# A change to a kernel

A Trainium2 kernel in raw Bass. Each change is traced through the code before it is run; then its result is given, and at the end why.

## The inputs

From the reference program:

~~~python
D_MODEL = 1024
BATCH = 1
SEQ = 1024
DEPTH = 1
DEC_BATCH = 1
DEC_SEQ = 64
PAST_LEN = 256
CHUNK = 64
N_META = 16
EPS = 1e-6
MLA_HEADS = 8
Q_LORA_RANK = 256
KV_LORA_RANK = 128
QK_NOPE_DIM = 64
ROPE_DIM = 32
V_HEAD_DIM = 64
ROPE_THETA = 10000.0
MLA_WIDTH = MLA_HEADS * V_HEAD_DIM
SM_SCALE = (QK_NOPE_DIM + ROPE_DIM) ** -0.5
Q_BLOCK = 128
HG_HEADS = 4
HG_KEY_DIM = 128
HG_VAL_DIM = 128
HG_KEY_WIDTH = HG_HEADS * HG_KEY_DIM
HG_WIDTH = HG_HEADS * HG_VAL_DIM
HG_BLOCK = 16
MIX_WIDTH = MLA_WIDTH + HG_WIDTH
IN_SPLITS = (Q_LORA_RANK, KV_LORA_RANK, ROPE_DIM, HG_KEY_WIDTH, HG_KEY_WIDTH, HG_WIDTH, HG_WIDTH)
IN_WIDTH = sum(IN_SPLITS)
N_GROUPS = 4
EXPERTS_PER_GROUP = 4
N_EXPERTS = N_GROUPS * EXPERTS_PER_GROUP
TOP_K = 2
EXPERT_FF = 256
kernel_name = 'hymba_mla_hgrn2_hmoe_stream'
~~~

The reference program's inputs, by name, type and shape:

~~~text
x_prompt: float32 [1, 1024, 1024]
x_sample: float32 [1, 64, 1024]
cache_ckv: float32 [1, 1, 256, 128]
cache_krope: float32 [1, 1, 256, 32]
state_hgrn: float32 [1, 1, 4, 128, 128]
meta_tokens: float32 [16, 1024]
attn_norm: float32 [1, 1024]
w_in: float32 [1, 1024, 2464]
q_norm: float32 [1, 256]
kv_norm: float32 [1, 128]
w_uq: float32 [1, 256, 8, 96]
w_uk: float32 [1, 128, 8, 64]
w_uv: float32 [1, 128, 8, 64]
hg_lb_logits: float32 [2, 512]
hg_gnorm: float32 [1, 128]
w_o: float32 [1, 1024, 1024]
ffn_norm: float32 [1, 1024]
w_router_group: float32 [1, 1024, 4]
b_router_group: float32 [1, 4]
w_router_expert: float32 [1, 1024, 16]
b_router_expert: float32 [1, 16]
w1: float32 [1, 16, 1024, 256]
w3: float32 [1, 16, 1024, 256]
w2: float32 [1, 16, 256, 1024]
final_norm: float32 [1024]
~~~

## The kernel

This version passes the check below. Parts that the changes do not touch are left out, as marked.

~~~python
from contextlib import ExitStack
import concourse.bass as bass
from concourse import mybir
F32 = mybir.dt.float32
F32R = mybir.dt.float32r
I32 = mybir.dt.int32
BF16 = mybir.dt.bfloat16
ALU = mybir.AluOpType
ACT = mybir.ActivationFunctionType
AX = mybir.AxisListType
P = 128
D = 1024
KC = D // P
NT = 9
LAST = 8
SAMPLE, META = 64, 16
ROWS = [P] * 8 + [SAMPLE + META]
T = 8 * P + SAMPLE + META
# ... lines 19 to 29 left out
NG, EG, NE, FF = 4, 4, 16, 256
PAST = 256
KB = NT + PAST // P
MOE_ROWS = [P] * 8 + [SAMPLE]
SLOT_TILES = (2 * sum(MOE_ROWS) - NE) // P + NE
SLOTS = SLOT_TILES * P
# ... lines 36 to 38 left out
Z_STAGE = 6
# ... lines 40 to 49 left out
C_VALID = C_IOTA + SLOT_TILES
C_TOK = C_VALID + NT
C_HALF = C_TOK + NT
C_END = C_HALF + NT * 4
# ... lines 54 to 84 left out
def hybrid_layer(nc, x_prompt, x_sample, cache_ckv, cache_krope, state_hgrn, meta_tokens, attn_norm, w_in, q_norm,
# ... lines 86 to 90 left out
    parts_floats = KC * T + 2 * KC * 512
    with nc.sbuf_tensor("arena", [P, arena_floats], F32) as arena:
        pass
    below_floats = arena_floats - 2 * parts_floats
    below = ctx.enter_context(nc.sbuf_tensor("below", [P, below_floats], F32))
    high = ctx.enter_context(nc.sbuf_tensor("high", [P, parts_floats], F32R))
    low = ctx.enter_context(nc.sbuf_tensor("low", [P, parts_floats], F32R))
    ps = ctx.enter_context(nc.psum_tensor("ps", [P, 8, 512], F32))
    class Region:
        def __init__(self, base, of=arena, floats=arena_floats):
            self.at, self.of, self.floats = base, of, floats
        def take(self, *dims):
            n = 1
            for d in dims:
                n *= d
            a = self.of[:, self.at:self.at + n]
            self.at += n
            assert self.at <= self.floats, self.at
            if len(dims) == 2:
                a = a.rearrange("p (a b) -> p a b", a=dims[0])
            if len(dims) == 3:
                a = a.rearrange("p (a b c) -> p a b c", a=dims[0], b=dims[1])
            return a
    def sem(name):
        return ctx.enter_context(nc.semaphore(name))
    keep = Region(0)
    tab = keep.take(C_END)
# ... lines 118 to 143 left out
    hi, lo = Region(0, high, parts_floats), Region(0, low, parts_floats)
    x_hi, x_lo = hi.take(KC, T), lo.take(KC, T)
    lead_at = hi.at + KC * 512
    w_hi, w_lo = ([q.take(KC, 512) for _ in range(2)] for q in (hi, lo))
    r = Region(below_floats + lead_at)
    xs = r.take(2, D)
    x_junk = r.take(D)
    assert r.at <= below_floats + parts_floats
    r = Region(below_floats + parts_floats + lead_at)
    x_row = r.take(X_RING, D)
    assert r.at <= arena_floats
    r = Region(hg_base)
# ... lines 156 to 163 left out
    assert r.at <= z_base
    r = Region(z_base)
# ... lines 166 to 168 left out
    hn_row = r.take(D)
    assert r.at <= keep.at
    r = Region(keep.at)
# ... lines 172 to 179 left out
    k_t = r.take(MH, T + PAST)
# ... lines 181 to 184 left out
    wo = r.take(KC, D)
# ... lines 186 to 188 left out
    fn_b = r.take(D)
# ... lines 190 to 192 left out
    p_base = r.at
    p_rows = r.take(3, D)
    p_t = r.take(2, 4, P)
    p_end = r.at
# ... lines 197 to 200 left out
    h_base = r.at
    h_row = r.take(2, D)
    h_stat = r.take(2, 2)
    r = Region(p_base)
    ckv_t = r.take(T + PAST)
    wuk = r.take(MH * NOPE)
    wuv = r.take(MH * VD)
    cache = r.take(2, CR + RD)
    m8 = r.take(P)
    assert r.at <= p_end
    r = Region(hg_base)
# ... lines 212 to 218 stand in the diff
    w2_in = r.take(2, D)
    r = Region(r.at)
    spread = Region(r.at)
    is_tile = spread.take(2 * NT, SLOT_TILES)
    spread.at = (spread.at + 1) // 2 * 2
    tok_at = spread.take(2 * NT, SLOT_TILES).bitcast(BF16)
    pos_at = spread.take(2 * NT, P // 2).bitcast(BF16)
    at_least = spread.take(2 * NT, SLOT_TILES)
# ... lines 227 to 232 stand in the diff
    y_row = r.take(2, D)
    assert spread.at <= r.at <= below_floats
    hi, lo = Region(0, high, parts_floats), Region(0, low, parts_floats)
    (w13_hi, w13_lo), (w2_hi, w2_lo) = ([[q.take(*dims) for _ in range(2)] for q in (hi, lo)]
# ... lines 237 to 257 stand in the diff
        eng.drain().then_inc(phase_end, 1)
        eng.wait_ge(phase_end, 4 * (n + 1))
    s_tab = sem("s_tab")
    s_tab0 = sem("s_tab0")
# ... lines 262 to 285 left out
    for g, (kind, _, _) in enumerate(GROUPS):
# ... lines 287 to 290 left out
    Z_FIRST = [next(n for n, z in enumerate(Z_OUT) if z[1] == g) for g in range(len(GROUPS))] + [len(Z_OUT)]
    ZN = T // 3
    Z_RING = 6
    Z_SLOT = {}
    for n, z in enumerate(Z_OUT):
# ... lines 296 to 381 left out
    held = None
    for st in STEPS:
        if st[0] == "score" and st[2] >= 2:
            held = st
            continue
        STEPS_ACT.append(st)
        if st[0] == "attn" and held:
            STEPS_ACT.append(held)
            held = None
# ... lines 391 to 443 left out
    s_h1st = sem("s_h1st")
# ... lines 445 to 469 left out
    def evacuate(eng, who, st):
        kind, i, hd = st
        t = ORDER[i] if i < NT else 0
        R = ROWS[t]
        cp = (lambda o, a: eng.activation(o, a, ACT.Copy)) if who == "act" else eng.tensor_copy
        keys = [k for k in (st + (g,) for g in range(2)) if k in PT_GROUP]
        for key in keys:
# ... lines 477 to 483 left out
            if kind == "kb":
# ... lines 485 to 488 left out
                cp(k_t[64:96, :, c:c + n], src[64:96, 3, 0:n].unsqueeze(1).to_broadcast([32, MH, n])).then_inc(rel, 1)
# ... lines 490 to 495 left out
            elif kind in ("wot", "hnt"):
                if kind == "wot":
                    eng.wait_ge(s_kv_out, 16 * 6)
                dst = mix_t if kind == "wot" else hn_t
                cp(dst[:, 4 * half:4 * half + 4, 0:R], src[:, :, 0:R]).then_inc(rel, 1)
            else:
# ... lines 502 to 506 left out
                else:
# ... lines 508 to 510 left out
                    if len(full) < len(bl):
                        ins = cp(p_t[0:SAMPLE, ip % 2, len(full), 0:R], src[0:SAMPLE, len(full), 0:R])
                    ins.then_inc(rel, 1)
    def attention_loads(sp):
# ... lines 515 to 532 left out
        for slot in range(Z_STAGE):
            sp.wait_ge(s_stage[slot], 16 * len(range(slot, len(Z_SLOT), Z_STAGE)))
# ... lines 535 to 543 left out
        sp.dma_start(br_b[:, 0:NG], b_router_group[0:1, :].to_broadcast([P, NG])).then_inc(s_br, 16)
        sp.dma_start(br_b[:, NG:], b_router_expert[0:1, :].to_broadcast([P, NE])).then_inc(s_br, 16)
        sp.dma_start(fn_b, ffn_norm[0:1, :].to_broadcast([P, D])).then_inc(s_fn, 16)
        load_fq(1)
        sp.wait_ge(s_kv_out, 16 * 6)
        def load_residual(i):
            t = ORDER[i]
            if t < 8:
                sp.dma_start(h_row[:, i % 2, :], x_prompt[0, t * P:(t + 1) * P, :]).then_inc(s_xres[i % 2], 32)
            else:
                sp.dma_start(h_row[0:SAMPLE, i % 2, :], x_sample[0]).then_inc(s_xres[i % 2], 16)
# ... lines 555 to 560 stand in the diff
        load_fq(2)
        for i in range(NT):
            t, R = ORDER[i], ROWS[ORDER[i]]
            if i + 2 < NT:
# ... lines 565 to 570 left out
            sp.dma_start(h1_dram[t * P:t * P + R, :], h_row[0:R, i % 2, :]).then_inc(s_h1st, 16)
            sp.wait_ge(s_hn, i + 1)
            sp.dma_start(hn_dram[t * P:t * P + R, :], hn_row[0:R, :]).then_inc(s_hnst, 16)
            if i + 2 < NT:
                sp.wait_ge(s_h1st, 16 * (i + 1))
# ... lines 576 to 579 left out
    def attention_pool(pool, rsqrt_mean):
        pool.memset(fc[:, :, SAMPLE + META:P], 1.0).then_inc(s_pad, 1)
        pool.memset(qc[:, :, SAMPLE + META:P], 0.0).then_inc(s_pad, 1)
        for st in STEPS:
            kind, i, _ = st
            if st == ("score", 0, 0):
                pool.wait_ge(s_wr, 32)
                pool.wait_ge(s_fnc, 16)
                pool.tensor_tensor(wr, wr, fn_c.unsqueeze(2).to_broadcast([P, KC, NG + NE]), ALU.mult).then_inc(s_wrn, 1)
# ... lines 589 to 591 left out
            if kind == "sq":
                R = ROWS[ORDER[i]]
                rsqrt_mean(h_stat[0:R, i % 2, 1:2], h_stat[0:R, i % 2, 0:1], D, s_hsq, s_hrs, i + 1)
    def attention_act(act):
        for st in STEPS_ACT:
# ... lines 597 to 601 left out
            if st in S_JOB:
# ... lines 603 to 612 left out
                if kind == "ho":
# ... lines 614 to 619 left out
                    for hh in range(HH):
                        ins = act.activation(o_sq[0:R, hh, :], o_row[0:R, hh, :], ACT.Square,
# ... lines 622 to 834 left out
    def rotate(dve, link, tm, x1, x2, cos, sin, o1, o2, done):
# ... lines 836 to 840 left out
        dve.tensor_tensor(o2, tm[2], tm[3], ALU.add).then_inc(done, 1)
    def latents_dve(dve, link):
# ... lines 843 to 846 left out
        dve.tensor_tensor(cq, cq, qn_b.unsqueeze(1).to_broadcast([P, NT, QR]), ALU.mult).then_inc(s_zn, 1)
        link(dve.tensor_tensor(ck, ck, z_sq[:, 1, :].unsqueeze(2).to_broadcast([P, NT, CR]), ALU.mult))
        dve.tensor_tensor(ck, ck, kvn_b.unsqueeze(1).to_broadcast([P, NT, CR]), ALU.mult).then_inc(s_zn, 1)
# ... lines 850 to 854 left out
    def attention_dve(dve, link):
# ... lines 856 to 864 left out
        for st in STEPS:
# ... lines 866 to 915 left out
            if st in S_JOB:
# ... lines 917 to 940 left out
                if kind == "vm":
                    dve.wait_ge(s_sps2, k + 1)
                    dve.tensor_tensor(v_meta, ps[:, bank, :], tab[:, C_BD:C_BD + HW], ALU.mult).then_inc(rel, 1)
                if kind == "kn" and i == 0 and hd == 2:
                    pt_wait_done(dve, ("kb", LAST, 0, 0))
                    dve.tensor_copy(m8.rearrange("p (h m) -> p h m", h=MH),
                                    ckv_t[:, MCOL:MCOL + META].unsqueeze(1).to_broadcast([P, MH, META])
                                    ).then_inc(s_m8, 1)
                if kind == "q":
                    s_wait_read(dve, st)
                    sm3 = [a[0:R, t, :].unsqueeze(1).to_broadcast([R, MH, 16]) for a in (c3, s3)]
                    q1, q2 = q_row[0:R, :, NOPE:NOPE + 16], q_row[0:R, :, NOPE + 16:QD]
                    rope(q1, q2, sm3[0], sm3[1], q1, q2, MH, R, s_qrope)
                if kind == "score":
                    a = i * MH + hd
                    w = main_width(t)
                    if hd == 0:
# ... lines 958 to 963 left out
                        if t == LAST:
                            link(dve.memset(meta_row[0:SAMPLE], NEG))
                        dve.tensor_reduce(sm_stat[0:R, 1, :], meta_row[0:R], AX.X, ALU.max)
                    dve.wait_ge(s_sps2, k + 1)
                    S = ps[:, bank:bank + 2, :].rearrange("p a b -> p (a b)")
                    if t == LAST:
                        link(dve.memset(S[SAMPLE:R, 0:w], NEG))
                    else:
                        link(dve.memset(S[0:64, w - 64:w], NEG))
                    link(dve.tensor_reduce(sm_stat[0:R, 0, hd:hd + 1], S[0:R, 0:w], AX.X, ALU.max))
                    dve.tensor_scalar(nbias[0:R, i % 2, hd:hd + 1], sm_stat[0:R, 0, hd:hd + 1],
                                      sm_stat[0:R, 1, hd:hd + 1], -SCALE, ALU.max, ALU.mult).then_inc(s_nb, 1)
                if kind == "wo":
                    dve.wait_ge(s_sps2, k + 1)
                    dve.wait_ge(s_xres[i % 2], 32 * (i // 2 + 1))
                    w = D // WO_PARTS
                    part = h_row[0:R, i % 2, hd * w:(hd + 1) * w]
                    dve.tensor_tensor(part, part, ps[0:R, bank, 0:w], ALU.add).then_inc(rel, 1)
                if kind == "rt":
# ... lines 983 to 985 left out
                    dve.scalar_tensor_tensor(out=logits[0:R, t, :], in0=ps[0:R, bank, 0:NG + NE],
                                             scalar=h_stat[0:R, i % 2, 1:2], in1=br_b[0:R, :], op0=ALU.mult,
                                             op1=ALU.add).then_inc(rel, 1)
            if kind == "mpv":
                mrow = meta_row[0:R]
                dve.wait_ge(s_nb, (i + 1) * MH)
                dve.scalar_tensor_tensor(out=pm_row[0:R], in0=mrow, scalar=SCALE,
                                         in1=nbias[0:R, i % 2, :].unsqueeze(2).to_broadcast([R, MH, META]),
                                         op0=ALU.mult, op1=ALU.add).then_inc(s_dm, 1)
                dve.wait_ge(s_pm, i + 1)
                s_wait_read(dve, ("score", i, MH - 1))
                link(dve.tensor_reduce(sm_stat[0:R, 3, :], pm_row[0:R], AX.X, ALU.add))
                link(dve.tensor_tensor(sm_stat[0:R, 3, :], sm_stat[0:R, 3, :], sm_stat[0:R, 2, :], ALU.add))
# ... lines 999 to 1001 left out
                dve.tensor_tensor(mix_row[0:R, :].rearrange("p (h v) -> p h v", h=MH),
                                  ps[0:R, 6, :].rearrange("p (h v) -> p h v", h=MH),
                                  sm_stat[0:R, 4, :].unsqueeze(2).to_broadcast([R, MH, VD]), ALU.mult
# ... lines 1005 to 1008 left out
                dve.scalar_tensor_tensor(out=hn_row[0:R], in0=h_row[0:R, i % 2, :], scalar=h_stat[0:R, i % 2, 1:2],
                                         in1=fn_b[0:R, :], op0=ALU.mult, op1=ALU.mult).then_inc(s_hn, 1)
    s_rexp_in = sem("s_rexp_in")
# ... lines 1012 to 1018 stand in the diff
    s_onehot = sem("s_onehot")
    s_toki = sem("s_toki")
    s_w13in = [sem(f"s_w13in{i}") for i in range(4)]
# ... lines 1022 to 1027 left out
    s_yst = [sem(f"s_yst{i}") for i in range(2)]
# ... lines 1029 to 1033 left out
    s_mg = sem("s_mg")
    s_mgt = sem("s_mgt")
    s_mga = sem("s_mga")
    s_mgv = sem("s_mgv")
    s_my = sem("s_my")
# ... lines 1039 to 1051 stand in the diff
        return len(range(j, SLOT_TILES, UN))
    def expert_turns(eng, body):
        turns = SLOT_TILES // UN - 1
        assert SLOT_TILES % UN == 0
# ... lines 1056 to 1063 left out
    def is_zero(s):
        return isinstance(s, int) and s == 0
    def chunk(w, c):
        return w[:, 2 * c:2 * c + 2, :]
    def expert(eng, s):
        e = eng.value_load(expert_of[0:1, bass.ds(s, 1)], min_val=0, max_val=NE - 1)
        if is_zero(s):
            return e, None
        return e, e != eng.value_load(expert_of[0:1, bass.ds(s - 1, 1)], min_val=0, max_val=NE - 1)
    def moe_loads(sp):
        sp.wait_ge(s_etab, 1)
        def body(it, j, first, last):
            s = it * UN + j
            e, new = expert(sp, s)
            rows13 = [w[0, bass.ds(e, 1)].rearrange("e (c p) f -> p (e c) f", p=P) for w in (w1, w3)]
            for c in range(WC):
                if not is_zero(s):
                    split = sp.to_reg(WC * (s - 1) + c + 1)
                    if c == 0:
                        sp.wait_ge(s_etab, 1)
                    sp.wait_ge(s_w13lo, split)
# ... lines 1085 to 1122 stand in the diff
        def gather(s):
            if s >= UN:
                pool.wait_ge(s_mx, s - UN + 1)
# ... lines 1126 to 1131 stand in the diff
                if s:
                    pool.wait_ge(s_w2lo, 2 * s + c - 1)
                pool.dma_start(w2_in[:, c], w2[0, bass.ds(e, 1), c * P:(c + 1) * P].rearrange("e p n -> p (e n)"),
                               cond=new).then_inc(s_w2in[c], 16)
# ... lines 1136 to 1138 left out
        for s in range(SLOT_TILES):
            for c in range(2):
                pool.wait_ge(s_w2hi, 2 * s + c + 1)
                pool.tensor_tensor(w2_lo[s % UN][:, c], w2_in[:, c], w2_hi[s % UN][:, c].bitcast(F32),
                                   ALU.subtract).then_inc(s_w2lo, 1)
            if s + 1 < SLOT_TILES:
# ... lines 1145 to 1168 stand in the diff
        def split_weights(s, j):
            for c in range(WC):
                act.wait_ge(s_w13in[c], 32 * (s + 1))
                if c == 0 and not (isinstance(s, int) and s < UN):
# ... lines 1173 to 1181 left out
        def y_half(s, j):
            act.wait_ge(s_my, s + 1)
            return act.activation(y_row[:, j, 0:512], ps[:, 6, :], ACT.Copy).then_inc(s_mya, 1)
        def split_second(s, j):
            if not (isinstance(s, int) and s < UN):
# ... lines 1187 to 1193 left out
        def body(it, j, first, last):
# ... lines 1195 to 1199 left out
            if not start:
                act.wait_ge(s_mg, s)
            act.activation(act_h, ps[:, 3 + j, 0:FF], ACT.Silu).then_inc(s_ms, 1)
# ... lines 1203 to 1214 left out
                split_second(s + 1, (j + 1) % UN)
        expert_turns(act, body)
        free_last(act)
        y_half(SLOT_TILES - 1, (SLOT_TILES - 1) % UN)
# ... lines 1219 to 1228 stand in the diff
        if j == 0:
            if isinstance(it, int) and it < 2:
                return
            n = it - 1
        else:
            n = it
        eng.wait_ge(s_yst[pj], n * 16)
    def free_last(eng):
        s = SLOT_TILES - 1
        eng.wait_ge(s_yst[s % UN], s // UN * 16)
    def moe_pe(pe):
        pe.wait_ge(s_cnt, 1)
        pe.matmul(ps[:, 0, 0:NT * NE], tab[:, C_TRI:C_TRI + P], rt[:, 15, :], start=True, stop=True)
        pe.matmul(ps[:, 1, 0:NT * NE], ones, rt[:, 15, :], start=True, stop=True).then_inc(s_rank, 1)
        pe.matmul(ps[:, 3, 0:P], ones, tab[:, C_TRI:C_TRI + P], start=True, stop=True).then_inc(s_col, 1)
        for k in range(2):
            for t in range(NT):
                n = k * NT + t
                if t == 0:
                    pe.wait_ge(s_onehot, 3 + k)
# ... lines 1249 to 1254 stand in the diff
            pe.matmul(out, x_hi, w_lo, start=False, stop=False)
            return pe.matmul(out, x_lo, w_hi, start=False, stop=stop)
        def turn(s, it, j):
            pe.wait_ge(s_xg[j], 16 * (it + 1))
# ... lines 1259 to 1264 left out
        def down(s, j):
# ... lines 1266 to 1269 left out
            if not is_zero(s):
                pe.wait_ge(s_mya, s)
                pe.wait_ge(s_myv, s)
# ... lines 1273 to 1280 left out
        def body(it, j, first, last):
            s = it * UN + j
            start = first and j == 0
            if not first:
                pe.wait_ge(s_mg, s - UN + 1)
# ... lines 1286 to 1299 left out
            pe.wait_ge(s_mg, s + 1)
# ... lines 1301 to 1303 left out
            for c in range(2):
                ins = pe.transpose(ps[:, 2, c * P:(c + 1) * P], g_row[:, c * P:(c + 1) * P], ident)
            ins.then_inc(s_mgt, 1)
        expert_turns(pe, body)
        down(SLOT_TILES - 1, (SLOT_TILES - 1) % UN)
        end_phase(pe, 2)
    def moe_dve(dve, link):
        row = lambda k: rt[:, k, :]
        v9 = lambda k, n: rt[:, k, 0:NT * n].rearrange("p (t n) -> p t n", t=NT)
        col = lambda k: rt[:, k, 0:NT]
        w4 = tab[:, C_W4:C_W4 + 4].unsqueeze(1).to_broadcast([P, NT, 4])
        def bc(x, n):
            return x.unsqueeze(2).to_broadcast([P, NT, n])
        def first_max(x, m, oh, tmp, tmp1):
            link(dve.tensor_reduce(m, x, AX.X, ALU.max))
            link(dve.tensor_tensor(tmp, x, bc(m, 4), ALU.is_equal))
            link(dve.tensor_tensor(tmp, tmp, w4, ALU.mult))
            link(dve.tensor_reduce(tmp1, tmp, AX.X, ALU.max))
# ... lines 1322 to 1327 left out
        t16 = rt[:, 10, :].rearrange("p (t g j) -> p t g j", t=NT, g=NG)
        link(dve.tensor_tensor(t16, le.rearrange("p t (g j) -> p t g j", g=NG),
                               oh_g.unsqueeze(3).to_broadcast([P, NT, NG, EG]), ALU.mult))
        link(dve.tensor_reduce(sel, t16.rearrange("p t g j -> p t j g"), AX.X, ALU.add))
        first_max(sel, m_1, oh_1, tmp, t1)
        link(dve.scalar_tensor_tensor(out=sel, in0=oh_1, scalar=-3e38, in1=sel, op0=ALU.mult, op1=ALU.add))
        first_max(sel, m_2, oh_2, tmp, t1)
        oh_b = v9(9, 4)
        link(dve.tensor_tensor(oh_g, oh_g, bc(tab[:, C_VALID:C_VALID + NT], 4), ALU.mult))
        link(dve.tensor_tensor(oh_b, oh_1, oh_2, ALU.add))
        def expert_row(k, oh, order="p (t g j) -> p t g j"):
            return dve.tensor_tensor(rt[:, k, :].rearrange(order, t=NT, g=NG),
                                     oh_g.unsqueeze(3).to_broadcast([P, NT, NG, EG]),
                                     oh.unsqueeze(2).to_broadcast([P, NT, NG, EG]), ALU.mult)
        expert_row(15, oh_b, "p (g j t) -> p t g j").then_inc(s_cnt, 1)
        link(dve.tensor_tensor(rt[:, 8, 0:36].rearrange("p (t n) -> p t n", t=NT), lg, bc(m_g, 4), ALU.subtract))
        dve.tensor_tensor(rt[:, 8, 36:45], m_2, m_1, ALU.subtract).then_inc(s_rexp_in, 1)
        expert_row(13, oh_1)
        link(expert_row(14, oh_2))
        dve.wait_ge(s_rexp, 1)
        link(dve.tensor_reduce(t1, rt[:, 8, 0:36].rearrange("p (t n) -> p t n", t=NT), AX.X, ALU.add))
        link(dve.reciprocal(t1, t1))
        link(dve.tensor_scalar(col(11), rt[:, 8, 36:45], 1.0, None, ALU.add))
# ... lines 1351 to 1356 stand in the diff
        incl_t = rt[:, 16, :].rearrange("p (e t) -> p e t", e=NE)
        link(dve.tensor_tensor_scan(rt[:, 16, :], seg,
                                    ps[:, 1, 0:NT * NE], 0.0, ALU.mult, ALU.add))
        count = incl_t[:, :, NT - 1]
        tiles, incl, offs, zero = (rt[:, 17, k * NE:(k + 1) * NE] for k in range(1, 5))
        dve.memset(zero, 0.0)
        over = rt[:, 18, :].rearrange("p (e k) -> p e k", e=NE)
        link(dve.tensor_tensor(over, count.unsqueeze(2).to_broadcast([P, NE, 9]),
                               tab[:, C_THR:C_THR + 9].unsqueeze(1).to_broadcast([P, NE, 9]), ALU.is_gt))
        link(dve.tensor_reduce(tiles, over, AX.X, ALU.add))
        link(dve.tensor_tensor_scan(incl, tiles, zero, 0.0, ALU.add, ALU.add))
        dve.tensor_tensor(places, incl_t.rearrange("p e t -> p t e"),
                          ps[:, 0, 0:NT * NE].rearrange("p (e t) -> p t e", t=NT), ALU.add)
        le_tab = rt[:, 19:23, :].rearrange("p a b -> p (a b)")[:, 0:SLOT_TILES * NE].rearrange(
            "p (s e) -> p s e", s=SLOT_TILES)
        link(dve.tensor_tensor(le_tab, incl.unsqueeze(1).to_broadcast([P, SLOT_TILES, NE]),
                               tab[:, C_IOTA:C_IOTA + SLOT_TILES].unsqueeze(2).to_broadcast([P, SLOT_TILES, NE]),
                               ALU.is_le))
        dve.tensor_tensor(offs, incl, tiles, ALU.subtract)
        link(dve.tensor_reduce(rt[:, 23, 0:SLOT_TILES], le_tab, AX.X, ALU.add))
        link(dve.tensor_scalar(offs, offs, float(P), None, ALU.mult))
        dve.tensor_scalar(expert_of, rt[:, 23, 0:SLOT_TILES], float(NE - 1), None, ALU.min).then_inc(s_etab, 1)
        link(dve.tensor_tensor(places, places, offs.unsqueeze(1).to_broadcast([P, NT, NE]), ALU.add))
        both = rt[:, 13:15, :].rearrange("p k (t e) -> p k t e", t=NT)
# ... lines 1381 to 1387 stand in the diff
        link(dve.tensor_scalar(low_end, slot, 1.0 / P, None, ALU.mult))
        link(dve.tensor_tensor(at_least, wide(low_end), iota, ALU.is_ge))
        link(dve.tensor_reduce(tile, at_least, AX.X, ALU.add))
        link(dve.scalar_tensor_tensor(out=place, in0=tile, scalar=-float(P), in1=slot, op0=ALU.mult, op1=ALU.add))
        link(dve.scalar_tensor_tensor(out=is_tile, in0=iota, scalar=1.0, in1=wide(tile), op0=ALU.add, op1=ALU.is_equal))
        dve.wait_ge(s_col, 1)
        dve.tensor_scalar(tok_at[:, :, SLOT_TILES:2 * SLOT_TILES], is_tile, tab[:, C_TOK:C_TOK + 1], None,
                          ALU.mult).then_inc(s_onehot, 1)
        for k in range(2):
            some = slice(k * NT, (k + 1) * NT)
            if k == 0:
                dve.tensor_tensor(tok_at[:, :, 0:SLOT_TILES].rearrange("p (k t) s -> p k t s", k=2),
                                  is_tile.rearrange("p (k t) s -> p k t s", k=2),
                                  tab[:, C_THR:C_THR + NT].unsqueeze(1).unsqueeze(3)
                                  .to_broadcast([P, 2, NT, SLOT_TILES]), ALU.mult).then_inc(s_onehot, 1)
            dve.tensor_tensor(pos_at[:, some, :], place[:, some].unsqueeze(2).to_broadcast([P, NT, P]),
                              ps[:, 3, 0:P].unsqueeze(1).to_broadcast([P, NT, P]), ALU.is_equal).then_inc(s_onehot, 1)
        dve.wait_ge(s_tokt, 1)
        link(dve.tensor_reduce(rt[:, 23, 0:SLOT_TILES], ps[:, 2, 0:2 * SLOT_TILES].rearrange("p (k s) -> p s k", k=2),
                               AX.X, ALU.add))
        dve.tensor_copy(tok_i, rt[:, 23, 0:SLOT_TILES]).then_inc(s_toki, 1)
        def split_weights(s, j):
            for c in range(WC):
                dve.wait_ge(s_w13in[c], 32 * (s + 1))
                dve.wait_ge(s_w13hi, WC * s + c + 1)
                if c == 0 and not (isinstance(s, int) and s < UN):
                    dve.wait_ge(s_mh, s - UN + 1)
                dve.tensor_tensor(chunk(w13_lo[j], c), chunk(w13_in, c), chunk(w13_hi[j], c).bitcast(F32),
                                  ALU.subtract).then_inc(s_w13lo, 1)
        def turned(s):
            for half in range(2):
# ... lines 1419 to 1421 left out
                hs = slice(4 * half, 4 * half + 4)
                dve.tensor_tensor(xg_lo[:, hs, :], ps[:, half, :].rearrange("p (a b) -> p a b", a=4),
                                  xg_hi[:, hs, :].bitcast(F32), ALU.subtract).then_inc(s_mxv, 1)
        def y_half(s, j):
# ... lines 1426 to 1433 stand in the diff
            if not last:
                split_weights(s + 1, (j + 1) % UN)
# ... lines 1436 to 1442 stand in the diff
                if not first:
                    free_y(dve, it, j)
                y_half(s - 1, (j - 1) % UN)
            dve.wait_ge(s_mga, s + 1)
            if not start:
                dve.wait_ge(s_my, s)
            dve.tensor_tensor(g_lo, ps[:, 2, 0:2 * P].rearrange("p (a b) -> p a b", a=2),
                              g_hi.bitcast(F32),
                              ALU.subtract).then_inc(s_mgv, 1)
        expert_turns(dve, body)
        free_last(dve)
# ... lines 1454 to 1478 stand in the diff
        return w_in[0].rearrange("(c p) n -> p c n", p=P)[:, 2 * c:2 * c + 2, a:a + n]
    def lo_done(g):
        return 2 + 4 * g
# ... lines 1482 to 1491 left out
    def split_lo(eng, g, c, done):
        n = GROUPS[g][2]
        eng.wait_ge(s_whi, 4 * g + c + 1)
        eng.tensor_tensor(w_lo[g % 2][:, 2 * c:2 * c + 2, 0:n], w_raw[:, g % 2, 2 * c:2 * c + 2, 0:n],
                          w_hi[g % 2][:, 2 * c:2 * c + 2, 0:n].bitcast(F32), ALU.subtract).then_inc(done, 1)
    blk = ctx.enter_context(nc.Block())
    @blk.sync
    def _(sp):
        sp.dma_start(tab[:, C_ID:C_ID + P], table[:, C_ID:C_ID + P]).then_inc(s_tab0, 16)
        sp.dma_start(tab[:, C_HALF:C_END], table[:, C_HALF:C_END]).then_inc(s_tab0, 16)
        def load_x(t):
            if t >= X_RING:
                sp.wait_ge(s_xs, t - X_RING + 1)
            if t < 8:
                sp.dma_start(x_row[:, t % X_RING, :], x_prompt[0, t * P:(t + 1) * P, :]).then_inc(s_xrow[t % X_RING], 32)
            else:
                sp.dma_start(x_row[0:SAMPLE, t % X_RING, :], x_sample[0]).then_inc(s_xrow[t % X_RING], 16)
                sp.dma_start(x_row[SAMPLE:SAMPLE + META, t % X_RING, :], meta_tokens).then_inc(s_xrow[t % X_RING], 16)
# ... lines 1510 to 1519 left out
        sp.dma_start(an_b, attn_norm[0:1, :].to_broadcast([P, D])).then_inc(s_norm_w, 16)
# ... lines 1521 to 1525 left out
        sp.dma_start(tab[:, C_ID + P:C_HALF], table[:, C_ID + P:C_HALF]).then_inc(s_tab, 16)
        sp.dma_start(masks, level_masks).then_inc(s_tab, 16)
        sp.dma_start(qn_b, q_norm[0:1, :].to_broadcast([P, QR])).then_inc(s_nw, 16)
        sp.dma_start(kvn_b, kv_norm[0:1, :].to_broadcast([P, CR])).then_inc(s_nw, 16)
        sp.dma_start(gn_b, hg_gnorm[0:1, :].to_broadcast([P, HK])).then_inc(s_hin, 16)
# ... lines 1531 to 1533 left out
        for n, (kind, g, m, k) in enumerate(Z_OUT):
            if n == Z_FIRST[g] and 2 <= g + 1 < len(GROUPS):
                load_w(g + 1)
            if n == Z_FIRST[3]:
                sp.wait_ge(s_zn, 3)
                lat, rop = z_mla[:, :, QR:QR + CR], z_mla[:, :, QR + CR:ZA]
                for dst_p, dst_s, src in ((ckv_prompt, ckv_sample, lat), (krope_prompt, krope_sample, rop)):
                    sp.dma_start(dst_p[0, 0, META:, :].rearrange("(t p) c -> p t c", p=P),
                                 src[:, 0:8, :]).then_inc(s_kv_out, 16)
                    sp.dma_start(dst_p[0, 0, 0:META, :], src[SAMPLE:SAMPLE + META, LAST, :]).then_inc(s_kv_out, 16)
                    sp.dma_start(dst_s[0, 0], src[0:SAMPLE, LAST, :]).then_inc(s_kv_out, 16)
            if kind == "mla":
                continue
            slot = Z_SLOT[n] % Z_STAGE
            rows = slice(col0(m), col0(m) + ROWS[m])
            if kind == "v":
                sp.wait_ge(s_zev, n + 1)
                sp.dma_start(v_dram[rows, :], stage[0:ROWS[m], slot, :]).then_inc(s_stage[slot], 16)
            if kind == "gate":
                sp.wait_ge(s_gs, m + 1)
                sp.dma_start(g_dram[rows, :], stage[0:ROWS[m], slot, :]).then_inc(s_stage[slot], 16)
            if kind == "q":
                sp.wait_ge(s_zev, n + 1)
                sp.dma_start(q_dram[:, m, k * ZN:(k + 1) * ZN], stage[:, slot, 0:ZN]).then_inc(s_stage[slot], 16)
            if kind == "f":
                sp.wait_ge(s_fk, n - Z_FIRST[g] + 1)
                sp.dma_start(f_dram[:, m, k * ZN:(k + 1) * ZN], stage[:, slot, 0:ZN]).then_inc(s_stage[slot], 16)
# ... lines 1561 to 1565 left out
    def _(pool):
        def rsqrt_mean(out, ssq, n, before, after, count, eps=EPS):
            pool.wait_ge(before, count)
            pool.tensor_scalar(out, ssq, 1.0 / n, eps, ALU.mult, ALU.add).then_inc(s_pool, 1)
# ... lines 1570 to 1595 left out
    def _(act):
# ... lines 1597 to 1610 left out
        def z_evacuate(n):
# ... lines 1612 to 1617 left out
            slot, turn = Z_SLOT[n] % Z_STAGE, Z_SLOT[n] // Z_STAGE
            if turn:
                act.wait_ge(s_stage[slot], 16 * turn)
            func = {"v": ACT.Copy, "gate": ACT.Silu, "q": ACT.Silu, "f": ACT.Sigmoid}[kind]
            if kind in ("f", "q"):
                act.activation(stage[:, slot, 0:ZN], ps[:, bank, 0:ZN], func).then_inc(s_zev, 1)
            else:
                act.activation(stage[0:ROWS[m], slot, :], ps[0:ROWS[m], bank, :], func).then_inc(s_zev, 1)
# ... lines 1626 to 1712 left out
    def _(dve):
        def link(ins):
            dve_chain[0] += 1
            ins.then_inc(s_dve, 1)
            dve.wait_ge(s_dve, dve_chain[0])
# ... lines 1718 to 1727 left out
        def x_low(t):
            for half in range(2):
                cols = slice(col0(t), col0(t) + ROWS[t])
                dve.wait_ge(s_xhi, 2 * t + half + 1)
                dve.tensor_tensor(x_lo[:, 4 * half:4 * half + 4, cols],
                                  ps[:, 6 + half, :].rearrange("p (a b) -> p a b", a=4)[:, :, 0:ROWS[t]],
                                  x_hi[:, 4 * half:4 * half + 4, cols].bitcast(F32), ALU.subtract).then_inc(s_xlo, 1)
# ... lines 1735 to 1751 left out
        dve.tensor_tensor(lb[:, 0, :], lbl[:, 0, :], lb[:, 2, :], ALU.subtract).then_inc(s_lb, 1)
        dve.tensor_tensor(lb[:, 1, :], lbl[:, 1, :], lb[:, 2, :], ALU.subtract).then_inc(s_lb, 1)
# ... lines 1754 to 1758 left out
        for n in range(Z_FIRST[4], Z_FIRST[5]):
# ... lines 1760 to 1762 left out
            dve.tensor_scalar(w, w, lb[:, 1, m:m + 1], lb[:, 0, m:m + 1], ALU.mult, ALU.add).then_inc(s_fk, 1)
# ... lines 1764 to 1788 left out
~~~

## The check

Each version is built for the chip and then run in the instruction-level simulator with its race detector on. The run must end, and the outputs must be finite and agree with the reference within bounds. A version can fail by a data race, a semaphore race, a deadlock, NaN or inf, wrong values, a read of memory that it has not written, or a refusal by the build. The simulator fills memory that was never written with NaN and refuses most reads of bytes that still belong to an earlier tile. The race detector takes semaphore waits and drains, with what follows from them, as order. Queue order serves between TensorE's matmuls and transposes, except in the row-tile case below; on another engine it does not order a compute instruction's write after an earlier compute instruction's read, whatever the distance. It also counts as data races, when nothing orders them, two engines on one PSUM bank and 32-partition quadrant, reads included; two matmuls from different row tiles of one tiling mode into one bank and quadrant; and two Pool instructions in which different Q7 cores both read or both write the same 16 partitions, the cores being counted from each operand's start partition. A wait on an engine's compute instruction covers its earlier compute instructions. Most reads of SBUF or PSUM bytes last written under another tensor's name are refused, padding included.

## Change 1, to the kernel above

~~~diff
--- before.py
+++ after.py
@@ -212,7 +212,9 @@
     rt = r.take(24, NT * NE)
     expert_of = r.take(SLOT_TILES).bitcast(I32)
     gates = r.take(2, NT)
-    slot_i = r.take(2, NT).bitcast(I32)
+    row_i = r.take(SLOT_TILES).bitcast(I32)
+    slot_gate = r.take(SLOT_TILES)
+    gate_now = r.take(2)
     tok_i = r.take(SLOT_TILES).bitcast(I32)
     r = Region(r.at, below, below_floats)
     w13_in = r.take(KC, 2 * FF)
@@ -227,6 +229,11 @@
     slot_f = spread.take(4, 2 * NT)
     places = spread.take(NT, NE)
     seg = spread.take(NE * NT)
+    gate_rest = spread.take(2, 2 * NT)
+    gate_part = spread.take(3, NT).bitcast(BF16)
+    spread.at = (spread.at + 1) // 2 * 2
+    more_at = spread.take(2 * NT, 2 * SLOT_TILES).bitcast(BF16)
+    row_f = spread.take(3, SLOT_TILES)
     xg = r.take(2, D)
     act_h = r.take(FF)
     g_row = r.take(FF)
@@ -237,21 +244,16 @@
                                         for dims in ((KC, 2 * FF), (2, D)))
     (xg_hi, xg_lo), (g_hi, g_lo) = ([q.take(*dims) for q in (hi, lo)] for dims in ((KC, P), (2, P)))
     r = Region(keep.at + 8000)
-    FB = 4
-    res = r.take(FB, D)
-    ya = r.take(FB, D)
-    yb = r.take(FB, D)
-    y_out = r.take(FB, D)
+    res = r.take(NT, D)
     fin_b = r.take(D)
     y_sq = r.take(D)
     y_stat = r.take(2, NT)
-    h1_dram = nc.dram_tensor("h1_dram", [T, D], F32).ap()
+    h1_dram = nc.dram_tensor("h1_dram", [T + P, D], F32).ap()
     hn_dram = nc.dram_tensor("hn_dram", [T, D], F32).ap()
     v_dram = nc.dram_tensor("v_dram", [T, HW], F32).ap()
     g_dram = nc.dram_tensor("g_dram", [T, HW], F32).ap()
     q_dram = nc.dram_tensor("q_dram", [P, HH, T], F32).ap()
     f_dram = nc.dram_tensor("f_dram", [P, HH, T], F32).ap()
-    y_dram = nc.dram_tensor("y_dram", [SLOTS, D], F32).ap()
     phase_end = sem("phase_end")
     phases = {"n": 0}
     def end_phase(eng, n):
@@ -555,6 +557,7 @@
                 sp.dma_start(h_row[SAMPLE:SAMPLE + META, i % 2, :], meta_tokens).then_inc(s_xres[i % 2], 16)
         load_residual(0)
         load_residual(1)
+        sp.dma_start(h1_dram[T:T + P, :], x_prompt[0, 0:P, :]).then_inc(s_spare, 16)
         s_wait_read(sp, ("ho", 0, 0))
         sp.dma_start(hgrn_sample[0, 0].rearrange("h k v -> k h v"), state_s).then_inc(s_out, 16)
         load_vg(1)
@@ -1012,7 +1015,11 @@
     s_rexp = sem("s_rexp")
     s_cnt = sem("s_cnt")
     s_rank = sem("s_rank")
-    s_slots = sem("s_slots")
+    s_spare = sem("s_spare")
+    s_gate = sem("s_gate")
+    s_more = sem("s_more")
+    s_moreps = sem("s_moreps")
+    s_rowi = sem("s_rowi")
     s_etab = sem("s_etab")
     s_tokt = sem("s_tokt")
     s_col = sem("s_col")
@@ -1039,13 +1046,11 @@
     s_mya = sem("s_mya")
     s_myv = sem("s_myv")
     s_fin_w = sem("s_fin_w")
-    s_res = [sem(f"s_res{i}") for i in range(FB)]
-    s_yab = [sem(f"s_yab{i}") for i in range(FB)]
-    s_comb = sem("s_comb")
+    s_res = [sem(f"s_res{i}") for i in range(NT)]
     s_ysq = sem("s_ysq")
     s_yrs = sem("s_yrs")
     s_yo = sem("s_yo")
-    s_yout = [sem(f"s_yout{i}") for i in range(FB)]
+    s_yout = sem("s_yout")
     UN = 2
     WC = 4
     def uses(j):
@@ -1085,38 +1090,21 @@
                 for k in range(2):
                     sp.dma_start(w13_in[:, 2 * c:2 * c + 2, k * FF:(k + 1) * FF], rows13[k][:, 2 * c:2 * c + 2, :],
                                  cond=new).then_inc(s_w13in[c], 16)
-            if not isinstance(s, int) or s >= 3:
-                store_y(s - 3)
-                sp.dma_start(y_dram[bass.ds((s - 3) * P, P), :], y_row[:, (j + 1) % UN, :]).then_inc(
-                    s_yst[(j + 1) % UN], 16)
-        def store_y(s):
-            sp.wait_ge(s_mya, s + 1)
-            sp.wait_ge(s_myv, s + 1)
         expert_turns(sp, body)
-        for s in range(SLOT_TILES - 3, SLOT_TILES):
-            store_y(s)
-            sp.dma_start(y_dram[s * P:(s + 1) * P, :], y_row[:, s % UN, :]).then_inc(s_yst[s % UN], 16)
         sp.wait_ge(phase_end, 12)
         sp.dma_start(fin_b, final_norm.rearrange("(a n) -> a n", a=1).to_broadcast([P, D])).then_inc(s_fin_w, 16)
-        def load_res(t):
-            R = MOE_ROWS[t]
-            if t >= FB:
-                sp.wait_ge(s_yo, t - FB + 1)
-            sp.dma_start(res[0:R, t % FB, :], h1_dram[t * P:t * P + R, :]).then_inc(s_res[t % FB], 16)
-        sp.wait_ge(s_h1st, 16 * NT)
-        for t in range(FB):
-            load_res(t)
+        for j in range(UN):
+            sp.wait_ge(s_yst[j], 16 * uses(j))
         for t in range(NT):
             R = MOE_ROWS[t]
+            sp.dma_start(res[0:R, t, :], h1_dram[t * P:t * P + R, :]).then_inc(s_res[t], 16)
+        for t in range(NT):
             sp.wait_ge(s_yo, t + 1)
             if t < 8:
-                sp.dma_start(y_prompt[0, t * P:(t + 1) * P, :], y_out[:, t % FB, :]).then_inc(s_yout[t % FB], 16)
+                sp.dma_start(y_prompt[0, t * P:(t + 1) * P, :], res[:, t, :]).then_inc(s_yout, 16)
             else:
-                sp.dma_start(y_sample[0], y_out[0:SAMPLE, t % FB, :]).then_inc(s_yout[t % FB], 16)
-            if t + FB < NT:
-                load_res(t + FB)
-        for j in range(FB):
-            sp.wait_ge(s_yout[j], 16 * len(range(j, NT, FB)))
+                sp.dma_start(y_sample[0], res[0:SAMPLE, t, :]).then_inc(s_yout, 16)
+        sp.wait_ge(s_yout, 16 * NT)
     def moe_pool(pool, rsqrt_mean):
         pool.wait_ge(s_toki, 1)
         pool.wait_ge(s_hnst, 16 * NT)
@@ -1126,6 +1114,18 @@
             pool.indirect_dma_start(
                 out=xg[:, s % UN, :], out_offset=None, in_=hn_dram,
                 in_offset=bass.IndirectOffsetOnAxis(ap=tok_i[:, s:s + 1], axis=0)).then_inc(s_xg[s % UN], 16)
+        def scatter(s):
+            if s == 0:
+                pool.wait_ge(s_rowi, 1)
+                pool.wait_ge(s_h1st, 16 * NT)
+                pool.wait_ge(s_spare, 16)
+            else:
+                pool.wait_ge(s_yst[(s - 1) % UN], 16 * ((s - 1) // UN + 1))
+            pool.wait_ge(s_mya, s + 1)
+            pool.wait_ge(s_myv, s + 1)
+            pool.indirect_dma_start(
+                out=h1_dram, out_offset=bass.IndirectOffsetOnAxis(ap=row_i[:, s:s + 1], axis=0),
+                in_=y_row[:, s % UN, :], in_offset=None, compute_op=ALU.add).then_inc(s_yst[s % UN], 16)
         def load_second(s):
             e, new = expert(pool, s)
             for c in range(2):
@@ -1145,24 +1145,14 @@
                 load_second(s + 1)
             if s + UN < SLOT_TILES:
                 gather(s + UN)
+            if s >= 2:
+                scatter(s - 2)
+        for s in range(SLOT_TILES - 2, SLOT_TILES):
+            scatter(s)
         end_phase(pool, 2)
-        for j in range(UN):
-            pool.wait_ge(s_yst[j], 16 * uses(j))
-        def fetch(t):
-            if t >= FB:
-                pool.wait_ge(s_comb, t - FB + 1)
-            for k, dst in enumerate((ya, yb)):
-                pool.indirect_dma_start(
-                    out=dst[0:MOE_ROWS[t], t % FB, :], out_offset=None, in_=y_dram,
-                    in_offset=bass.IndirectOffsetOnAxis(ap=slot_i[0:MOE_ROWS[t], k, t:t + 1], axis=0)
-                    ).then_inc(s_yab[t % FB], 16)
-        for t in range(FB):
-            fetch(t)
         for t in range(NT):
             R = MOE_ROWS[t]
             rsqrt_mean(y_stat[0:R, 1, t:t + 1], y_stat[0:R, 0, t:t + 1], D, s_ysq, s_yrs, t + 1)
-            if t + FB < NT:
-                fetch(t + FB)
     def moe_act(act):
         act.wait_ge(s_rexp_in, 1)
         act.activation(rt[:, 8, 0:45], rt[:, 8, 0:45], ACT.Exp).then_inc(s_rexp, 1)
@@ -1219,10 +1209,10 @@
         end_phase(act, 2)
         for t in range(NT):
             R = MOE_ROWS[t]
-            act.wait_ge(s_comb, t + 1)
+            act.wait_ge(s_res[t], 16)
             if t:
                 act.wait_ge(s_ysq, t)
-            act.activation(y_sq[0:R], res[0:R, t % FB, :], ACT.Square,
+            act.activation(y_sq[0:R], res[0:R, t, :], ACT.Square,
                            accum_out=y_stat[0:R, 0, t:t + 1]).then_inc(s_ysq, 1)
     def free_y(eng, it, j):
         pj = (j - 1) % UN
@@ -1249,6 +1239,13 @@
                 ins = pe.matmul(ps[:, 2, 0:2 * SLOT_TILES], pos_at[0:MOE_ROWS[t], n, :], tok_at[0:MOE_ROWS[t], n, :],
                                 start=n == 0, stop=n == 2 * NT - 1)
         ins.then_inc(s_tokt, 1)
+        pe.wait_ge(s_more, 4)
+        for k in range(2):
+            for t in range(NT):
+                n = k * NT + t
+                ins = pe.matmul(ps[:, 5, 0:4 * SLOT_TILES], pos_at[0:MOE_ROWS[t], n, :], more_at[0:MOE_ROWS[t], n, :],
+                                start=n == 0, stop=n == 2 * NT - 1)
+        ins.then_inc(s_moreps, 1)
         def product(out, parts, w, start, stop):
             (x_hi, x_lo), (w_hi, w_lo) = parts, w
             pe.matmul(out, x_hi, w_hi, start=start, stop=False)
@@ -1351,6 +1348,12 @@
         link(dve.reciprocal(col(11), col(11)))
         link(dve.tensor_tensor(gates[:, 0, :], t1, col(11), ALU.mult))
         link(dve.tensor_tensor(gates[:, 1, :], gates[:, 0, :], rt[:, 8, 36:45], ALU.mult))
+        left = gates.rearrange("p k t -> p (k t)")
+        for n in range(3):
+            link(dve.tensor_copy(gate_part[:, n, :], left))
+            if n < 2:
+                link(dve.tensor_tensor(gate_rest[:, n, :], left, gate_part[:, n, :], ALU.subtract))
+                left = gate_rest[:, n, :]
         dve.memset(seg.rearrange("p (e t) -> p e t", e=NE)[:, :, 1:], 1.0)
         link(dve.memset(seg.rearrange("p (e t) -> p e t", e=NE)[:, :, 0:1], 0.0))
         dve.wait_ge(s_rank, 1)
@@ -1381,7 +1384,6 @@
         link(dve.tensor_tensor(both, both, places.unsqueeze(1).to_broadcast([P, 2, NT, NE]), ALU.mult))
         slot, tile, place, low_end = (slot_f[:, k, :] for k in range(4))
         link(dve.tensor_reduce(slot.rearrange("p (k t) -> p k t", k=2), both, AX.X, ALU.add))
-        dve.tensor_copy(slot_i, slot.rearrange("p (k t) -> p k t", k=2)).then_inc(s_slots, 1)
         def wide(x):
             return x.unsqueeze(2).to_broadcast([P, 2 * NT, SLOT_TILES])
         iota = tab[:, C_IOTA:C_IOTA + SLOT_TILES].unsqueeze(1).to_broadcast([P, 2 * NT, SLOT_TILES])
@@ -1426,8 +1428,24 @@
             dve.wait_ge(s_my, s + 1)
             dve.tensor_copy(y_row[:, j, 512:1024], ps[:, 7, :]).then_inc(s_myv, 1)
         split_weights(0, 0)
+        dve.tensor_copy(more_at[:, :, 0:SLOT_TILES], is_tile).then_inc(s_more, 1)
+        for n in range(3):
+            dve.tensor_tensor(more_at[:, :, (n + 1) * SLOT_TILES:(n + 2) * SLOT_TILES], is_tile,
+                              gate_part[:, n, :].unsqueeze(2).to_broadcast([P, 2 * NT, SLOT_TILES]),
+                              ALU.mult).then_inc(s_more, 1)
         dve.wait_ge(s_mx, 1)
         turned(0)
+        dve.wait_ge(s_moreps, 1)
+        held, far = ps[:, 5, 0:SLOT_TILES], row_f[:, 2, :]
+        dve.tensor_reduce(slot_gate, ps[:, 5, SLOT_TILES:4 * SLOT_TILES].rearrange("p (k s) -> p s k", k=3), AX.X, ALU.add)
+        link(dve.tensor_scalar(row_f[:, 0, :], held, -1.0, 1.0, ALU.mult, ALU.add))
+        link(dve.tensor_scalar(far, row_f[:, 0, :], tab[:, C_TOK:C_TOK + 1], float(T), ALU.mult, ALU.add))
+        link(dve.tensor_tensor(row_f[:, 1, :], far, row_f[:, 0, :], ALU.mult))
+        link(dve.tensor_tensor(row_f[:, 1, :], row_f[:, 1, :], rt[:, 23, 0:SLOT_TILES], ALU.add))
+        dve.tensor_copy(row_i, row_f[:, 1, :]).then_inc(s_rowi, 1)
+        def link_gate(s, j):
+            dve.tensor_copy(gate_now[:, j:j + 1], slot_gate[:, bass.ds(s, 1)]).then_inc(s_gate, 1)
+            dve.wait_ge(s_gate, s + 1)
         def body(it, j, first, last):
             s = it * UN + j
             start = first and j == 0
@@ -1436,7 +1454,9 @@
             dve.wait_ge(s_ms, s + 1)
             if not start:
                 dve.wait_ge(s_mgt, s)
-            dve.tensor_tensor(g_row, act_h, ps[:, 3 + j, FF:2 * FF], ALU.mult).then_inc(s_mg, 1)
+            link_gate(s, j)
+            dve.scalar_tensor_tensor(out=g_row, in0=act_h, scalar=gate_now[:, j:j + 1], in1=ps[:, 3 + j, FF:2 * FF],
+                                     op0=ALU.mult, op1=ALU.mult).then_inc(s_mg, 1)
             if not last:
                 turned(s + 1)
             if not start:
@@ -1454,25 +1474,12 @@
         y_half(SLOT_TILES - 1, (SLOT_TILES - 1) % UN)
         end_phase(dve, 2)
         dve.wait_ge(s_fin_w, 16)
-        def finish(t):
+        for t in range(NT):
             R = MOE_ROWS[t]
             dve.wait_ge(s_yrs, t + 1)
-            if t >= FB:
-                dve.wait_ge(s_yout[t % FB], 16 * (t // FB))
-            dve.scalar_tensor_tensor(out=y_out[0:R, t % FB, :], in0=res[0:R, t % FB, :], scalar=y_stat[0:R, 1, t:t + 1],
-                                     in1=fin_b[0:R, :], op0=ALU.mult, op1=ALU.mult).then_inc(s_yo, 1)
-        for t in range(NT):
-            R = MOE_ROWS[t]
-            dve.wait_ge(s_res[t % FB], 16 * (t // FB + 1))
-            dve.wait_ge(s_yab[t % FB], 32 * (t // FB + 1))
-            x = res[0:R, t % FB, :]
-            link(dve.scalar_tensor_tensor(out=x, in0=ya[0:R, t % FB, :], scalar=gates[0:R, 0, t:t + 1], in1=x,
-                                          op0=ALU.mult, op1=ALU.add))
-            dve.scalar_tensor_tensor(out=x, in0=yb[0:R, t % FB, :], scalar=gates[0:R, 1, t:t + 1], in1=x,
-                                     op0=ALU.mult, op1=ALU.add).then_inc(s_comb, 1)
-            if t:
-                finish(t - 1)
-        finish(NT - 1)
+            x = res[0:R, t, :]
+            dve.scalar_tensor_tensor(out=x, in0=x, scalar=y_stat[0:R, 1, t:t + 1], in1=fin_b[0:R, :], op0=ALU.mult,
+                                     op1=ALU.mult).then_inc(s_yo, 1)
     N_OUT = 2
     def w_rows(g, c):
         _, a, n = GROUPS[g]
~~~

### Trace

1. The hunks in order.
- Layout, kept part: `slot_i` goes; `row_i`, `slot_gate` (32 words each) and `gate_now` (2) come in.
- Layout, `spread`: `gate_rest`, `gate_part`, `more_at` and `row_f` are added behind `seg`.
- Final phase: `res` becomes `[NT, D]`; `ya`, `yb`, `y_out` and `y_dram` go; `h1_dram` gains P rows.
- Attention loads: rows T to T+127 of `h1_dram` are filled from `x_prompt`, `s_spare` += 16.
- Semaphores: `s_slots`, `s_yab` and `s_comb` go; `s_spare`, `s_gate`, `s_more`, `s_moreps` and `s_rowi` come; `s_res` has 9 entries; `s_yout` is single.
- SP: the `y_dram` stores go; the residual loads now wait on `s_yst`.
- Pool: `scatter(s)` adds `y_row` rows into `h1_dram`; `fetch` goes.
- ACT: the square waits on `s_res[t]`.
- PE: 18 matmuls of `pos_at` by `more_at` into bank 5, then `s_moreps`.
- DVE: gates are split into three bf16 parts; `more_at` is built from `is_tile` after `split_weights(0, 0)`; `row_i` and `slot_gate` are computed; `g_row` is scaled by the gate; the finish is simplified.

2. Shapes. `SLOT_TILES` = (2*1088 - 16)//128 + 16 = 16 + 16 = 32. `more_at` takes 18 x 64 floats, as bf16 [18, 128] = 4*32 columns, matching `ps[:, 5, 0:4 * SLOT_TILES]`, 128 fp32 columns within one bank. `gate_part` takes 3 x 9 floats, bf16 [3, 18], matching `left` with 18 entries. These agree.

3. Offsets. After `w2_in` come `r = Region(r.at)` and `spread = Region(r.at)`, so both start at one arena address, called 0 here. `spread`: `is_tile` 0-576, `tok_at` 576-1152, `pos_at` 1152-2304, `at_least` 2304-2880, `slot_f` to 2952, `places` to 3096, `seg` to 3240, `gate_rest` to 3276, `gate_part` to 3303, `more_at` about 3304-4456, `row_f` to about 4552 (a float more here or there for rounding to even). `r`: `xg[0]` 0-1024, `xg[1]` 1024-2048, `act_h` to 2304, `g_row` to 2560, `y_row[0]` to 3584, `y_row[1]` to 4608. The assert `spread.at <= r.at` holds, 4552 against 4608. The two sets alias on purpose, so every spread read must end before the aliasing buffer is first written.

4. Is that still so for `is_tile`? Before the change its last reads were the `tok_at` products, which come before `s_onehot` completes, then PE's matmuls, `s_tokt`, and DVE's `tensor_copy(tok_i, ...).then_inc(s_toki, 1)`. Pool starts with `pool.wait_ge(s_toki, 1)` and `pool.wait_ge(s_hnst, 16 * NT)`. `gather(0)` then writes `xg[:, 0, :]`, floats 0-1024. Inside it, `if s >= UN: pool.wait_ge(s_mx, ...)` is skipped for s = 0 and 1. In the old code this was safe.

5. In the new code DVE, after incrementing `s_toki`, runs `split_weights(0, 0)` and only then `dve.tensor_copy(more_at[:, :, 0:SLOT_TILES], is_tile)` and three `tensor_tensor` ops that again read `is_tile`, floats 0-576. `gather(0)` writes exactly those floats. What orders the gather after these reads? The DVE reads signal `s_more`, whose only printed wait is PE's `pe.wait_ge(s_more, 4)`. PE then signals `s_moreps`, awaited only by DVE.

6. Could the left-out lines 1136 to 1138 order it? Those three lines hold the first calls of the gathers and are unchanged, so they cannot name the new `s_more` or `s_moreps`. Could an older semaphore imply it? DVE's first later signal of an older name is `s_mxv` in `turned(0)`, behind `dve.wait_ge(s_mx, 1)`. That needs PE's first turn, which waits `s_xg[0]`, which `gather(0)` itself increments. PE's later signals have the same dependence. A wait by Pool on any of them before `gather(0)` would be a cycle. The `s_w13lo` increments of `split_weights(0, 0)` precede the reads. So no order exists.

7. The same for `pos_at`: the new PE matmuls read floats 1152-2304 after `s_more` reaches 4, while `gather(1)` writes 1024-2048 with no wait on `s_mx`. The old matmuls were closed by `s_tokt`; the new ones are not closed towards Pool. That is a second unordered pair, and the values would be damaged too if the gather lands first, since the DVE also waits for the first weight chunks before touching `is_tile`.

8. Other aliases. `act_h` (over `pos_at`) is written after PE's first turn, issued after the matmuls on TensorE. `y_row` over `more_at` and `row_f` is written after `s_my`, also later in PE's order, and DVE's own `row_f` reads lie before many waited links. These close.

9. Scatter. Empty slots: held = 0, so row = (C_TOK + T) * 1 + 0. With `tab[:, C_TOK]` the in-tile token number, that is T + p, distinct and inside T + P rows. Filled slots: 0 plus the token. One tile belongs to one expert and a token's two experts differ, so no index repeats in one DMA. The Trainium skill's DMA page asks for a semaphore wait between accumulates on the same bytes; `scatter(s)` waits `s_yst[(s - 1) % UN]` at 16*((s-1)//UN + 1): s = 1 waits 16, s = 2 waits 16 on entry 1, s = 31 waits 256 on entry 0. It closes. Accumulate from GpSimd is the engine that page requires. Old `h1_dram` rows are covered by `s_h1st` and `s_spare`.

10. Progress. `scatter(s - 2)` follows Pool's turn s; `free_y` in body s needs the store of tile s - 3, issued in Pool's turn s - 1, whose `s_w2hi` comes from ACT's body s - 2. PE's wait for `s_more` needs DVE's `split_weights(0, 0)` only, which does not need PE. No cycle is seen. `link_gate` increments `s_gate` once per s and waits s + 1. SP waits 16*16 on each `s_yst` before loading `res`, so the final reads follow every scatter.

11. Weighing. The certain fault is `gather(0)`'s DMA write of `xg[0]` against the DVE reads of `is_tile`, present on every schedule since nothing orders them; `gather(1)` against `pos_at` is the second. Wrong values would follow from the same overlap, but the race detector should report the unordered pair first. The forecast is a data race.

Verdict before the run: it fails with a data race (chance of passing: 4 in 100).

### Result

The version failed with a data race.

~~~text
RaceCondition: Single-core race (core 0)
READ(arena) without proper synchronization with prior op WRITE(arena) that updates s_xg0 to 16, but this READ only waited on s_xg0 >= 0. The prior op is SDMA packets on SWDGE queue 0 (qPoolDynamic) engines 0,1,2,3,4,5,6,7,8,9,10,11,12,13,14,15 (#0 on engine 0).
Prior Instruction I-1183 :  PL DMACopy out=[dt.float32@arena_set+11851:[[53200, 128], [1, 1024]]] in=[dt.float32@hn_dram_set:[[1024, 1104], [1, 1024]], dt.int32@arena_set+5675:[[53200, 128], [1, 1]], R[Pool_last_index_1181]] queue=qPoolDynamic mode=Copy oob_is_err=True cce_op=AluOpType.bypass single_packet=False ant_dge_precooked=False  update:S[s_xg0]+=16
Current Instruction I-11306 : DVE TensorCopy out=[dt.bfloat16@arena_set+30312:[[106400, 128], [128, 18], [1, 32]]] in=[dt.float32@arena_set+11851:[[53200, 128], [1, 576]]]  update:S[s_more]++1
~~~

## Trying a fix

Step 5 found this fault and step 7 its twin on `pos_at`. I-1183 is `gather(0)` writing 1024 floats at 11851 and raising `s_xg0`; I-11306 is the first `s_more` copy, reading 576 floats of `is_tile` there. Pool must await `s_moreps`, with `more_at` built beforehand.

~~~diff
--- before.py
+++ after.py
@@ -1108,4 +1108,5 @@
     def moe_pool(pool, rsqrt_mean):
         pool.wait_ge(s_toki, 1)
+        pool.wait_ge(s_moreps, 1)
         pool.wait_ge(s_hnst, 16 * NT)
         def gather(s):
@@ -1409,4 +1410,9 @@
                                AX.X, ALU.add))
         dve.tensor_copy(tok_i, rt[:, 23, 0:SLOT_TILES]).then_inc(s_toki, 1)
+        dve.tensor_copy(more_at[:, :, 0:SLOT_TILES], is_tile).then_inc(s_more, 1)
+        for n in range(3):
+            dve.tensor_tensor(more_at[:, :, (n + 1) * SLOT_TILES:(n + 2) * SLOT_TILES], is_tile,
+                              gate_part[:, n, :].unsqueeze(2).to_broadcast([P, 2 * NT, SLOT_TILES]),
+                              ALU.mult).then_inc(s_more, 1)
         def split_weights(s, j):
             for c in range(WC):
@@ -1429,9 +1435,4 @@
             dve.tensor_copy(y_row[:, j, 512:1024], ps[:, 7, :]).then_inc(s_myv, 1)
         split_weights(0, 0)
-        dve.tensor_copy(more_at[:, :, 0:SLOT_TILES], is_tile).then_inc(s_more, 1)
-        for n in range(3):
-            dve.tensor_tensor(more_at[:, :, (n + 1) * SLOT_TILES:(n + 2) * SLOT_TILES], is_tile,
-                              gate_part[:, n, :].unsqueeze(2).to_broadcast([P, 2 * NT, SLOT_TILES]),
-                              ALU.mult).then_inc(s_more, 1)
         dve.wait_ge(s_mx, 1)
         turned(0)
~~~

`s_moreps` follows PE's reads of `pos_at` and, through `s_more` at 4, DVE's reads of `is_tile`, so both gathers come after them. With `more_at` built before `split_weights(0, 0)`, the new wait needs no weight chunk and no load that Pool issues; no cycle is seen. No space is added. The risk is a second fault in the scatter or the register-indexed gate, which the first race hid. Chance of passing: 74 in 100.

The patched version passed the check.

The run confirms that the build, the race detector and the values accept the patched version, which was not run on a chip. It does not test the two changes apart. The patch cures the fault by real order. `gather(0)` now also waits for the 18 matmuls, which only `gather(1)` needs; `s_more` at 4 would do for it. Given up is the sound overlap of `gather(0)` with those matmuls; the overlap of `gather(0)` with the reads of `is_tile`, and that of `gather(1)` with the reads of `pos_at`, were the fault.

## Why change 1 failed

The rule that decides the case is the check's: the detector takes waits and drains, with what follows from them, as order, so where two buffers share bytes every old read of those bytes must be ordered before the new buffer's first write to them. Before the change the last reads of `is_tile` and `pos_at` ended before `s_toki`, through DVE order and `s_tokt`, so Pool's one wait on `s_toki` covered both.

A chip could be harmed: DVE first waits for weight chunks, so gathered rows can replace `is_tile` and corrupt `more_at`, hence `row_i` and the gates (not run).

The trace in hindsight. The forecast was right. Steps 3 to 5 decided it: the aliased layout, then the reads after `s_toki`.

Step 6 rested on left-out lines 1136 to 1138, said to hold the gather calls. The message shows that no order came from them for `gather(0)`.

The second fault of step 7, `gather(1)` over `pos_at`, floats 1024-2048 against 1153-2305 (with `tok_at` rounded up from the odd base 11851), is not named by the message. It follows from the printed lines only if left-out lines 1136 to 1138 hold no wait between the two gathers: step 6 shows a cycle for a wait before `gather(0)`, but a wait on PE's first turn between the gathers would not be one. The patched version closes both pairs with one wait on `s_moreps`, so its pass does not show the second pair by itself. The pass also bears out steps 9 and 10 on the scatter and on progress, as far as one simulated run can; it does not test what step 10 says of `s_more` behind `split_weights(0, 0)`, since the patch moved those lines.

To carry over. When a change adds later reads or writes of a scratch buffer that shares its space with a later buffer, find the first write of the later buffer to the shared bytes, and check that every new access of those bytes, on every engine, is ordered before that write, by the signal that already releases it or by a new one.
